# A change to a kernel

A Trainium2 kernel in raw Bass. Each change is traced through the code before it is run; then its result is given, and at the end why.

## The inputs

From the reference program:

~~~python
D_MODEL = 2048
BATCH = 1
SEQ = 256
DEPTH = 2
GRID_W = 64
CTX_LEN = 256
HD = 64
H_A = 8
D_A = H_A * HD
H_B = 12
HKV_B = 4
D_B = H_B * HD
KV_B = HKV_B * HD
H_C = 6
NOPE_C = 128
ROPE_DIM = 64
QK_C = NOPE_C + ROPE_DIM
V_C = 128
D_C = H_C * V_C
Q_LORA = 768
KV_LORA = 512
D_MIX = D_A + D_B + D_C
N_IN = 3 * D_A + D_B + 2 * KV_B + Q_LORA + KV_LORA + ROPE_DIM + D_MIX
NA_ROWS = 8
NA_COLS = 16
SW_WINDOW = 128
SW_BLOCK = 128
Q_BLOCK = 128
ROPE_BASE = 10000.0
ADA_SCALE = 0.5
EPS = 1e-6
NEG_INF = -1e30
DEPTH_2 = 1
N_META = 16
POOL_WIDTH = D_MODEL
POOL_WINDOWS = (2, 4, 8, 16)
N_POOL_GROUPS = len(POOL_WINDOWS)
POOL_GROUP = POOL_WIDTH // N_POOL_GROUPS
CONV_WIDTH = D_MODEL
CONV_K = 3
N_BRANCHES = 2
FFN_HIDDEN = ((8 * D_MODEL // 3 + 255) // 256) * 256
IN_PROJ_WIDTH = POOL_WIDTH + 3 * CONV_WIDTH + N_BRANCHES * D_MODEL
_drawn_inputs = setup_inputs
def setup_inputs(seed=0):
    out = dict(first_inputs(seed))
    for name, value in second_inputs(seed + 1).items():
        if name != "x":
            out[name + "_2"] = value
    return out
def setup_inputs(seed=0):
    import zlib
    import numpy as np
    out = dict(_drawn_inputs(seed))
    spreads = {}
    factors = {'norm_w': 8.0,
     'b_ada': 8.0,
     'qn_a': 8.0,
     'kn_a': 8.0,
     'rpb_a': 8.0,
     'qn_b': 8.0,
     'kn_b': 8.0,
     'sink_b': 8.0,
     'qa_norm': 8.0,
     'kva_norm': 8.0,
     'w_qb': 3.327,
     'qn_c': 8.0,
     'kn_c': 8.0,
     'norm_mix_g_2': 2.993,
     'b_gate_2': 8.0,
     'pool_scale_2': 47.021,
     'norm_ffn_g_2': 20.173,
     'norm_final_g_2': 7.772}
    for name, (base, spread) in spreads.items():
        noise = np.random.default_rng([zlib.crc32(name.encode()), seed]).standard_normal(out[name].shape)
        drawn = base * np.exp(spread * noise) if base else spread * noise
        out[name] = __import__('jax').numpy.asarray(drawn.astype(out[name].dtype))
    for name, factor in factors.items():
        out[name] = (out[name] * factor).astype(out[name].dtype)
    return out
~~~

## The kernel

This version passes the check below. Parts that the changes do not touch are left out, as marked.

~~~python
import concourse.bass as bass
import numpy as np
from concourse import mybir
F32 = mybir.dt.float32
F32R = mybir.dt.float32r
ALU = mybir.AluOpType
ACT = mybir.ActivationFunctionType
AXX = mybir.AxisListType.X
P = 128
D = 2048
DT = D // P
L = 256
DEPTH = 2
HD = 64
H_A, H_B, H_C = 8, 12, 6
NOPE, ROPE = 128, 64
QK_C = NOPE + ROPE
Q_LORA, KV_LORA = 768, 512
GRID_W, NA_COLS, NA_ROWS = 64, 16, 8
SW = 128
META = 16
N2 = META + L
FFN = 5632
FT = FFN // P
WINDOWS = (2, 4, 8, 16)
EPS = 1e-6
NEG = -1e30
BIG = 3e38
CH = 1024
# ... lines 30 to 43 left out
    at, out = 0, {}
# ... lines 45 to 48 left out
CONST, NCONST = table([
    ("ident", P), ("fold", HD), ("band", 5 * P), ("cols", GRID_W), ("cos", 2 * HD), ("sin", 2 * HD), ("mean", 1), ("sum4", 2),
    ("eps", 1)])
PARAM, NPARAM = table([
# ... lines 53 to 59 stand in the diff
        self.sem, self.step, self.n, self.table = nc.alloc_semaphore(name), step, 0, {}
    def up(self, *keys):
        self.n += self.step
        for k in keys:
            self.table[k if isinstance(k, tuple) else (k,)] = self.n
        return self.sem, self.step
    def at(self, *key):
        return self.sem, self.table[key] if Sig.known else 0
    def last(self):
        return self.sem, self.n
class Quiet:
    def then_inc(self, sem, step):
        return self
    def wait_ge(self, sem, n):
        return self
# ... lines 75 to 78 left out
class Group:
    def __init__(self, kind, layer, index, kt, width, cols, n, x, pieces, source, ready=None):
        self.kind, self.layer, self.index, self.kt, self.width, self.cols = kind, layer, index, kt, width, cols
        self.n, self.x, self.pieces, self.source, self.ready = n, x, pieces, source, ready
        self.kpc = CH // width
        self.nch = -(-kt // self.kpc)
        self.base = self.before = self.after = self.id = None
X_KINDS = ("ckv", "cq0", "cq1", "kvb", "qb", "ka", "qa", "va", "wqb", "wkvb")
# ... lines 87 to 100 left out
    for kind, cols, tt in (("ckv", cols_of(ckv, 512), tk), ("cq0", cols_of(cq, 512), tq),
                           ("cq1", cols_of(cq + 512, 256) + hb[8:], tq),
                           ("kvb", cols_of(kb, 256) + cols_of(vb, 256), tk), ("qb", hb[:8], tq),
                           ("ka", cols_of(ka, 512), tk), ("qa", cols_of(qa, 512), tq),
                           ("va", cols_of(va, 512), tk)):
# ... lines 106 to 116 left out
def tail_groups():
    def span(a):
        return [(a, a + 512)]
    mix, ffn = [], []
# ... lines 121 to 129 left out
    for j in range(4):
        mix.append(Group("ga", None, j, DT, 512, span(4 * D + 512 * j), L, "latent", 4, "w_in_2"))
        mix.append(Group("gbr", None, j, DT, 512, span(5 * D + 512 * j), L, "latent", 1, "w_in_2"))
        mix.append(Group("mix", None, j, DT, 512, span(512 * j), L, "conv", 4, "conv_out_w_2",
                         "conv" if j == 0 else None))
    for j in range(4):
        mix.append(Group("wo", None, j, DT, 512, span(512 * j), L, "mixed", 4, "w_o_2", "mixed" if j == 0 else None))
    for g in range(FT // 2):
# ... lines 138 to 144 stand in the diff
        self.kind, self.tile = UNITS[unit]
        self.layer, self.s, self.unit, self.stream, self.qt = layer, s, unit, stream, qt
        self.nk = 256 if stream else 512
        self.k0 = 256 if stream else 0
        self.q0 = 256 * stream + P * qt
# ... lines 150 to 157 left out
class Plan:
# ... lines 159 to 161 left out
        self.queue, self.at, self.left = [], 0, {}
    def add(self, *step):
        self.steps.append(step)
# ... lines 165 to 177 left out
    def gemm(self, groups):
        for _ in self.chunks(groups):
            pass
    def chunks(self, groups, made_before=0):
        for g in groups:
            g.base = 4 * self.turn
            self.turn ^= 1
            g.before, self.owner[g.base] = self.owner[g.base], g
        for g, after in zip(groups, groups[1:] + [None]):
            g.after, g.starts = None, True
            done = 0
            waiting, self.pending = self.pending, []
            made = made_before if g is groups[0] else 0
            for c in range(g.nch):
                if g.ready in ("h", "hn_mix", "hn_ffn", "cq", "y"):
                    upto = min(g.kt, 2 * c + 4)
                    for k in range(made, upto):
                        self.add("make", g, k)
                    made = upto
                if g.kind == "wqb" and (g.index == 1 or g.index == 2 and c == 0):
                    self.add("make_kv", g.layer, 3 * (g.index - 1) + c)
                while len(self.splits) < g.m0 + c + 1 + LEAD and self.at < len(self.queue):
                    self.split()
                if c == g.nch - 1 and after is not None and done == len(waiting):
                    g.after = after
                self.add("chunk", g, c)
                if g.kind in ("wout", "wo", "down") and g.index == 2 and c == 0:
                    self.add("sqrt_table")
                upto = -(-(c + 1) * len(waiting) // g.nch)
                for p in waiting[done:upto]:
                    self.add("evac", *p)
                done = upto
                yield c
            self.pending = [(g, p) for p in range(g.pieces)]
        for g in groups:
            if g.after is not None:
                g.after.starts = False
# ... lines 215 to 221 left out
def make_plan():
    pl = Plan()
    every = []
    layers = [layer_groups(l) for l in range(DEPTH)]
    mix, ffn = tail_groups()
# ... lines 227 to 240 left out
    for _ in range(LEAD):
# ... lines 242 to 247 left out
        for _ in range(n):
# ... lines 249 to 253 left out
    for l, (first, second, third) in enumerate(layers):
# ... lines 255 to 259 left out
        pl.add("barrier", ("gemm", l))
        pl.left[l] = pl.owner
        pl.turn, pl.owner = 0, {0: None, 4: None}
# ... lines 263 to 274 left out
        chunks = pl.chunks(third, 3)
# ... lines 276 to 279 left out
        for _ in chunks:
            pass
        pl.flush()
    pl.add("tail")
# ... lines 284 to 290 stand in the diff
def build(nc, d):
    pl = make_plan()
    S = {}
    def sig(name, step=1):
        S[name] = Sig(nc, name, step)
        return S[name]
    raw_in = [sig(f"raw_in{i}", 16) for i in range(RAW)]
    hi, lo, used, ada_used = sig("hi"), sig("lo"), sig("used"), sig("ada_used")
    a_ev, v_ev, p_ev, e_ev = sig("a_ev"), sig("v_ev"), sig("p_ev"), sig("e_ev")
    scored, turned, valued = sig("scored"), sig("turned"), sig("valued")
    maxed, normed, v_copied, a_copied, exped = (sig(n) for n in ("maxed", "normed", "v_copied", "a_copied", "exped"))
    y_made = sig("y_made")
    param_in, const_in, x_in, meta_in, rope_in = (
        sig(n, 16) for n in ("param_in", "const_in", "x_in", "meta_in", "rope_in"))
    xo_in = {a: sig(f"xo_in{a}", 16) for a in (0, 6, 12)}
# ... lines 306 to 312 stand in the diff
    place = [(nc.sbuf_base + 63) // 64 * 64]
    def region(nbytes):
        at = place[0]
# ... lines 316 to 318 left out
    def sb(name, shape, dt, at):
        return nc.alloc_sbuf_tensor_at("sb_" + name, list(shape), dt, offset=at)
    def own(name, shape, dt=F32):
        return sb(name, shape, dt, region(4 * int(np.prod(shape[1:]))))
    const = own("const", [P, NCONST])
    param = own("param", [P, NPARAM])
# ... lines 325 to 330 left out
    ssq = own("ssq", [P, 8, 8])
    rq = own("rq", [P, 4, 4])
    sk = own("sk", [P, 4])
    rope = own("rope", [P, 4, 2, 2 * HD])
# ... lines 335 to 338 left out
    TB = 2048
    block = region(16 * TB * 2 + 32 * TB + 1024 + 12 * TB)
    HB = 16 * TB
# ... lines 342 to 345 left out
    bias = [sb(f"bias{t}", [P, 9, 256], F32, block + HB + 3 * TB + t * 9 * 1024) for t in range(2)]
    t_at = block + 2 * HB
    T = sb("T", [P, 32, 512], F32, t_at)
# ... lines 349 to 354 left out
    SC = sb("scr", [P, 12, 512], F32, s_at)
# ... lines 356 to 369 left out
    hn_at = block + 2 * FT * N2 * 4
    NH = sb("hn_hi", [P, DT, N2], F32R, hn_at)
    NL = sb("hn_lo", [P, DT, N2], F32R, hn_at + NB)
    t3_at = hn_at + 2 * NB
    res_at = block + 153600 - NB
    assert t3_at + 4 * N2 * 4 <= res_at and block + 5 * NB + 4 * (N2 + 2) * 4 <= hn_at
# ... lines 376 to 383 stand in the diff
        a, b = CONST[name]
        return const[0:rows, a:b]
    def Pm(name, i, n=1):
        a = PARAM[name][0] + i
        return param[:, a:a + n]
    ident = C("ident")
# ... lines 390 to 440 left out
    ada_opens = {8: 0, 20: 1}
    def ada_bank(g):
# ... lines 443 to 449 stand in the diff
                "kvb": (T_KB, Pm("kn_b", l))}
    heads_at = {"qa": (0, 8), "ka": (0, 8), "qb": (0, 8), "cq1": (256, 4), "kvb": (0, 4)}
    rope_kind = {"qb": 0, "cq1": 0, "kvb": 1}
    def squares_of(tag):
        if tag == "x":
            return SC[:, 5, :], [SC[:, 6, :], SC[:, 7, :]], 512, 5, DT
        if tag == 0:
# ... lines 457 to 465 stand in the diff
        return RES[:, k, :] if tag == 1 else RES[:, k, META:]
    def token_tiles(n):
        return [(t, a, min(P, n - a)) for t, a in enumerate(range(0, n, P))]
    def sync_engine(SP):
        SP.dma_start(param[:, :], d["param"]).then_inc(*param_in.up("in"))
        for n, what in enumerate(pl.loads):
            s = n % RAW
            if n >= RAW:
                was = pl.loads[n - RAW]
                if was[0] == "ada":
                    SP.wait_ge(*ada_used.at(was[1], was[2]))
                else:
                    SP.wait_ge(*lo.at(was[0].id, was[1]))
            width = CH
            if what[0] != "ada":
                g, c = what
# ... lines 482 to 489 stand in the diff
        def ada_chunk(g, c, n):
            PE.wait_ge(*raw_in[n % RAW].at(n))
# ... lines 492 to 509 left out
        def mean(tag, buf, first, last, *keys):
            n, bank = squares_of(tag)[2:4]
            for t, a, w in token_tiles(n):
                mm = PE.matmul(PS[0:w, bank, t:t + 1], buf[:, a:a + w], C("mean"), start=first and t == 0, stop=last,
                               skip_group_check=True)
            mm.then_inc(*e_ev.up(*keys))
        def rstd_rows(tag):
            n, bank = squares_of(tag)[2:4]
            PE.wait_ge(*v_ev.at("recip", tag))
            for t, a, w in token_tiles(n):
                mm = PE.matmul(PS[:, bank, a:a + w], ssq[0:w, 0, t:t + 1].to_broadcast([w, P]), ident[0:w, 0:w],
                               start=True, stop=True)
            mm.then_inc(*e_ev.up(("rows", tag)))
        def ready(g, k):
# ... lines 524 to 537 left out
            elif g.ready == "ffn":
                PE.wait_ge(*v_ev.at("ffn", k))
        def banks_left(g):
            for e in drains[g.kind]:
                PE.wait_ge(*{"a": a_ev, "v": v_ev, "p": p_ev}[e].at("free", g.id))
# ... lines 543 to 545 left out
        def chunk(g, c):
            m = g.m0 + c
            s = m % RING
            PE.wait_ge(*lo.at(g.id, c))
# ... lines 550 to 554 left out
            for j, k in enumerate(ks):
                ready(g, k)
                if k == g.kt - 1 and g.after is not None:
# ... lines 558 to 564 stand in the diff
                        xt = slice(P * t, P * t + P)
# ... lines 566 to 571 stand in the diff
                        w = slice(w0 + t * P, w0 + t * P + P)
                        if g.kind == "kpe":
                            PE.matmul(o, whi[:, s, w], xh, start=k == 0, stop=False)
                            mm = PE.matmul(o, whi[:, s, w], xl, start=False, stop=k == g.kt - 1)
                            continue
                        PE.matmul(o, whi[:, s, w], xh, start=k == 0, stop=False)
# ... lines 578 to 583 stand in the diff
                if p == 0:
                    PE.wait_ge(*a_ev.at("kpt", l))
                    for t in range(4):
                        mm = PE.matmul(PS[:, g.base, t * P:t * P + HD], SC[:, 7, t * P:(t + 1) * P], C("fold"), start=True,
                                       stop=True)
                    mm.then_inc(*e_ev.up(("kpt", l)))
            elif g.kind in X_KINDS and g.kind != "va":
# ... lines 591 to 601 left out
                if g.kind in ("wqb", "wkvb"):
                    step = QK_C if g.kind == "wqb" else P
                    for h in range(2):
                        PE.transpose(PS[:, b, h * P:h * P + P], q[:, step * h:step * h + P], ident)
                    mm = PE.transpose(PS[:, b, 2 * P:3 * P], r[:, 0:P], ident)
                else:
# ... lines 608 to 615 stand in the diff
                    PE.wait_ge(*p_ev.at("sq", tag, npool - 1))
                    PE.wait_ge(*v_ev.at("free", before_last(g).id))
                    mean(tag, acc, True, False, ("msq", tag, -1))
                if k >= npool:
                    PE.wait_ge(*a_ev.at("sq", tag, k))
# ... lines 621 to 623 left out
        def attention_left(l, half):
            slots = slots_of(l)
            last = len(slots) - 1
            if half == 0:
                PE.wait_ge(*maxed.at(l, last, 1))
            else:
                PE.wait_ge(*v_copied.at(l, last))
                PE.wait_ge(*a_copied.at(l, last))
                PE.wait_ge(*y_made.at(l, slots[last].unit, slots[last].stream))
                PE.wait_ge(*v_ev.at("ada", 19 if l == 0 else 23))
        def score(l, slots, s):
# ... lines 635 to 644 left out
            if t.kind == "C":
                for h in range(2):
                    head = 2 * t.tile + h
                    PE.matmul(out[h], T[:, T_QN + head, qs], key_nope(head)[:, ks], start=True, stop=True,
                              skip_group_check=True)
# ... lines 650 to 692 left out
        for st in pl.steps:
# ... lines 694 to 705 left out
            elif st[0] == "mean":
                PE.wait_ge(*p_ev.at("sq", "x", DT - 1))
                PE.wait_ge(*const_in.at("in"))
                mean("x", squares_of("x")[0], True, True, ("msq", "x", DT - 1))
            elif st[0] == "layer":
                rstd_rows("x" if st[1] == 0 else 0)
                if st[1] == 0:
                    PE.wait_ge(*v_ev.at("ada", ADA_FIRST - 1))
                    PE.wait_ge(*v_ev.at("rstd", "x"))
                else:
                    PE.wait_ge(*v_ev.at("rstd", 0))
            elif st[0] in ("tail", "ffn"):
# ... lines 718 to 725 stand in the diff
    def o_prior(t):
        if t.stream:
# ... lines 728 to 741 left out
    def scalar_engine(AC):
        def split(m):
# ... lines 744 to 750 left out
            if m >= RING:
                was = pl.splits[m - RING]
                AC.wait_ge(*used.at(was[0].id, was[1]))
# ... lines 754 to 759 left out
        def square(tag, k):
            acc, bufs, n, _, npool = squares_of(tag)
            src = square_source(tag, k)
            if k == 0:
                AC.activation(acc[:, 0:n], src, ACT.Square).then_inc(*a_ev.up(("sq", tag, 0)))
                return
            if k >= 3:
                if k - 2 < npool:
                    AC.wait_ge(*p_ev.at("sq", tag, k - 2))
                else:
                    AC.wait_ge(*e_ev.at("msq", tag, k - 2))
            AC.activation(bufs[k % 2][:, 0:n], src, ACT.Square).then_inc(*a_ev.up(("sq", tag, k)))
        def root(tag):
            n, bank = squares_of(tag)[2:4]
            AC.wait_ge(*e_ev.at("msq", tag, DT - 1))
            full, rest = n // P, n % P
            ins = AC.activation(ssq[:, 0, 0:full], PS[:, bank, 0:full], ACT.Sqrt, bias=C("eps"))
            if rest:
                ins = AC.activation(ssq[0:rest, 0, full:full + 1], PS[0:rest, bank, full:full + 1], ACT.Sqrt,
                                    bias=C("eps", rest))
            ins.then_inc(*a_ev.up(("root", tag)))
        def make_h(l, k):
# ... lines 782 to 789 left out
            AC.wait_ge(*a_ev.last())
            if k == 0 and l:
                AC.wait_ge(*used.at("done", layer_last[l - 1].id))
            AC.activation(HH[:, k, :], SC[:, 3 + i, :], ACT.Copy).then_inc(*a_ev.up(("h", l, k)))
        def make_hn(tag, k):
            n = N2 if tag == "hn_mix" else L
            AC.wait_ge(*v_ev.at("xs", tag, k))
            AC.activation(NH[:, k, 0:n], T2[:, 4 + k % 2, 0:n], ACT.Copy).then_inc(*a_ev.up((tag, k)))
        def evac(g, p):
            l, gid = g.layer, g.id
            if p == 0:
                AC.wait_ge(*used.at("done", gid))
            if g.kind == "z":
# ... lines 803 to 805 left out
                AC.activation(SC[:, 8 + p, 0:g.n], PS[:, g.base + p, 0:g.n], ACT.Silu).then_inc(
# ... lines 807 to 809 left out
            elif g.kind == "va":
                if p < 4:
                    AC.activation(VA[:, p, :], PS[:, g.base + p, :], ACT.Copy).then_inc(
# ... lines 813 to 825 stand in the diff
                    AC.wait_ge(*v_ev.at("zeroed"))
                if k >= 2:
                    AC.wait_ge(*v_ev.at("pooled", k - 2))
                AC.activation(T2[:, 4 * (p % 2), 16 + N2 - g.n:16 + N2], PS[:, g.base + p, 0:g.n], ACT.Copy).then_inc(
                    *a_ev.up(("u", k), *([("free", gid)] if p == 3 else [])))
                AC.wait_ge(*v_ev.at("pool_sum", k))
                AC.activation(PH[:, k, 0:L], T2[:, 4 * (p % 2) + 3, 0:L], ACT.Copy).then_inc(*a_ev.up(("pooled", k)))
            elif g.kind == "gc":
# ... lines 834 to 837 left out
                ins.then_inc(*a_ev.up(("gc", g.index), ("free", gid)))
            elif g.kind == "gb":
                k = 4 * g.index + p
                AC.wait_ge(*v_ev.at("conv_y", k))
                AC.activation(CHI[:, k, 0:L], T3[:, p % 2, 0:L], ACT.Copy).then_inc(*a_ev.up(("conv", k)))
            elif g.kind == "ga":
# ... lines 844 to 846 left out
                AC.activation(T3[:, 2 + p % 2, 0:L], PS[:, g.base + p, 0:L], ACT.Sigmoid,
                              bias=Pm("b_gate", k)).then_inc(
                    *a_ev.up(("ga", k), *([("free", gid)] if p == 3 else [])))
            elif g.kind == "gbr":
                if g.index:
                    AC.wait_ge(*v_ev.at("mix_read", g.index - 1))
                for m in range(4):
                    ins = AC.activation(G4[:, m, 0:L], PS[:, g.base + m, 0:L], ACT.Sigmoid,
                                        bias=Pm("b_gate", DT + 4 * g.index + m))
# ... lines 856 to 870 left out
        def kpe(g, p):
# ... lines 872 to 878 left out
            AC.activation(SC[:, 5, 256 + t * HD:256 + (t + 1) * HD], PS[:, g.base, t * P:t * P + HD], ACT.Square,
                          accum_out=sk[:, t:t + 1]).then_inc(
                *a_ev.up(("sk", l, t), *([("free", g.id)] if t == 3 else [])))
        squared = {}
        def heads(g, p):
            l, nt = g.layer, g.n // P
            if p < nt:
                t = p
                key = (g.id, t)
                sq = SC[:, t % 2, :]
# ... lines 889 to 922 left out
            if t >= 0:
# ... lines 924 to 927 left out
                free = [("free", g.id)] if t == nt - 1 else []
# ... lines 929 to 993 left out
        def att(l, slots, s):
            if 2 <= s < len(slots) + 2:
# ... lines 996 to 998 left out
                if prior is not None:
                    AC.wait_ge(*valued.at(l, prior, t.stream))
                AC.activation(pt_of(t, 1)[:, :, P * t.qt:P * t.qt + P],
                              PS[:, 5, 0:t.nk].rearrange("p (a b) -> p a b", b=P), ACT.Copy).then_inc(
                    *a_copied.up((l, s - 2)))
        for st in pl.steps:
# ... lines 1005 to 1018 left out
            elif st[0] == "layer":
                root("x" if st[1] == 0 else 0)
            elif st[0] == "tail":
                root(1)
# ... lines 1023 to 1029 stand in the diff
                    make_h(g.layer, k)
                elif g.ready == "cq":
                    make_cq(g.layer, k)
# ... lines 1033 to 1061 left out
    def vector_engine(VE):
# ... lines 1063 to 1085 left out
        def rstd(tag, dst):
            n, bank = squares_of(tag)[2:4]
            VE.wait_ge(*a_ev.at("root", tag))
            full, rest = n // P, n % P
            ins = VE.reciprocal(ssq[:, 0, 0:full], ssq[:, 0, 0:full])
            if rest:
                ins = VE.reciprocal(ssq[0:rest, 0, full:full + 1], ssq[0:rest, 0, full:full + 1])
            ins.then_inc(*v_ev.up(("recip", tag)))
            VE.wait_ge(*e_ev.at("rows", tag))
            VE.tensor_copy(dst[:, 0:n], PS[:, bank, 0:n]).then_inc(*v_ev.up(("rstd", tag)))
            VE.wait_ge(*v_ev.last())
# ... lines 1097 to 1103 left out
        def scaled(l, k):
# ... lines 1105 to 1111 left out
        def make_h(l, k):
            if k == 0:
                scaled(l, 0)
            if k + 1 < DT:
                scaled(l, k + 1)
# ... lines 1117 to 1124 stand in the diff
                VE.wait_ge(*v_ev.at(tag, k - 2))
            VE.scalar_tensor_tensor(T2[:, 4 + k % 2, 0:n], RES[:, k, N2 - n:], Pm(wname, k), T2[:, 1, 0:n], ALU.mult,
# ... lines 1127 to 1136 left out
        def evac(g, p):
            l, gid = g.layer, g.id
            if p == 0:
                VE.wait_ge(*used.at("done", gid))
            if g.kind in X_KINDS and g.kind != "va":
                heads(g, p)
            elif g.kind == "wout":
# ... lines 1144 to 1146 left out
                for t in range(1 if l else 2):
                    c = slice(256 * t, 256 * t + 256)
                    o = RES[:, k, META:] if l else T[:, k, c]
# ... lines 1150 to 1162 stand in the diff
                if k == 0:
                    VE.wait_ge(*v_ev.at("hn_mix", DT - 1))
                    for j in range(8):
                        ins = VE.memset(T2[:, j, 0:16], 0.0)
# ... lines 1167 to 1169 left out
                while step < w_:
                    dst = base + 1 + (src - base) % 2
                    a, b = 16 + N2 - g.n + 2 * step - 1, 16 + N2
                    VE.tensor_tensor(T2[:, dst, a:b], T2[:, src, a:b], T2[:, src, a - step:b - step], ALU.add).then_inc(
                        *v_ev.up())
                    VE.wait_ge(*v_ev.last())
                    src, step = dst, step * 2
                VE.scalar_tensor_tensor(T2[:, base + 3, 0:L], T2[:, src, 16 + META:16 + N2], 1.0 / w_,
                                        T2[:, base, 16 + META:16 + N2], ALU.mult, ALU.subtract).then_inc(
                    *v_ev.up(("pool_sum", k)))
                VE.wait_ge(*a_ev.at("pooled", k))
                VE.tensor_tensor(PL[:, k, 0:L], T2[:, base + 3, 0:L], PH[:, k, 0:L].bitcast(F32), ALU.subtract).then_inc(
                    *v_ev.up(("pooled", k)))
            elif g.kind == "ya":
                for m in range(4):
                    k = 4 * g.index + m
                    ins = VE.tensor_scalar(YA[:, k, 0:L], PS[:, g.base + m, 0:L], Pm("pool_scale", k), None, ALU.mult)
                ins.then_inc(*v_ev.up(("ya", g.index), ("free", gid)))
# ... lines 1188 to 1199 left out
                VE.tensor_scalar(Y, CV[:, p, META - 2:N2 - 2], Pm("conv_w", k), None, ALU.mult).then_inc(*v_ev.up())
                for tap in (1, 2):
                    VE.wait_ge(*v_ev.last())
                    VE.scalar_tensor_tensor(Y, CV[:, p, META - 2 + tap:N2 - 2 + tap], Pm("conv_w", DT * tap + k), Y,
                                            ALU.mult, ALU.add).then_inc(*v_ev.up())
# ... lines 1205 to 1238 left out
                VE.tensor_tensor(FL[:, f, 0:L], Y, FH[:, f, 0:L].bitcast(F32), ALU.subtract).then_inc(*v_ev.up(("ffn", f)))
        def heads(g, p):
            l, nt = g.layer, g.n // P
            if p < nt:
                t = p
                key = (g.id, t)
                sq, q, r = SC[:, t % 2, :], SC[:, 2 + t % 3, :], SC[:, 5 + t % 2, :]
# ... lines 1246 to 1327 left out
            if t >= 0:
                key = (g.id, t)
                free = [("free", g.id)] if t == nt - 1 else []
# ... lines 1331 to 1411 left out
        for st in pl.steps:
# ... lines 1413 to 1450 left out
            elif st[0] == "rq":
                VE.tensor_tensor(rq[:, :, 0], rq[:, :, 0], rq[:, :, 1], ALU.add).then_inc(*v_ev.up(("rq_sum", st[1])))
# ... lines 1453 to 1467 stand in the diff
            layer_last[g.layer] = g
    def pool_engine(PO):
        def square(tag, k):
            acc, bufs, n, _, npool = squares_of(tag)
            if 1 <= k < npool:
                PO.wait_ge(*a_ev.at("sq", tag, k))
                if k > 1:
                    PO.wait_ge(*p_ev.last())
                PO.tensor_tensor(acc[:, 0:n], acc[:, 0:n], bufs[k % 2][:, 0:n], ALU.add).then_inc(*p_ev.up(("sq", tag, k)))
        def load_rope(l):
            PO.dma_start(rope[:, :, :, :].rearrange("p a b c -> p (a b c)"), d["rope"][l]).then_inc(*rope_in.up(l))
        def make_rope(l):
            PO.wait_ge(*rope_in.at(l))
            for j, name in enumerate(("cos", "sin")):
                v = rope[:, :, j, :]
                PO.tensor_tensor(v, v, C(name).unsqueeze(1).to_broadcast([P, 4, 2 * HD]), ALU.mult).then_inc(*p_ev.up())
            PO.wait_ge(*p_ev.last())
            for kind, scale in ((0, HD ** -0.5), (2, QK_C ** -0.5)):
                v = rope[:, kind, :, :]
                PO.tensor_scalar(v, v, float(scale), None, ALU.mult).then_inc(*p_ev.up(("rope", l)))
            PO.wait_ge(*p_ev.last())
        def swap(dst, src, n, kind, t, *keys):
            w_ = rope[:, kind, 1, t * HD:(t + 1) * HD].rearrange("p (b c) -> p b c", c=32)
            PO.wait_ge(*p_ev.last())
# ... lines 1492 to 1539 left out
        def load_x(l, a, b):
            n, src = (L, d["x1"]) if l else (2 * L, d["x"])
            PO.dma_start(T[:, 16 + a:16 + b, 0:n], src[:, a:b, 0:n]).then_inc(*xo_in[a].up(l))
        def load_bias(l, t):
            PO.dma_start(bias[t][:, 0:8, :].rearrange("p a b -> p (a b)"), d["bias"][l, t]).then_inc(*bias_in[t].up(l))
            PO.memset(bias[t][:, 8, :], 0.0).then_inc(*p_ev.up())
        def mask_bias(l, t):
            PO.wait_ge(*bias_in[t].at(l))
            v = bias[t][:, 0:8, :].rearrange("p a (b c) -> p (a b) c", c=GRID_W)
            PO.tensor_tensor(v, v, C("cols").unsqueeze(1).to_broadcast([P, 4 * H_A, GRID_W]), ALU.add).then_inc(
                *p_ev.up(("bias", l, t)))
        for st in pl.steps:
            if st[0] == "start":
                PO.memset(cond[:, :, :], 0.0).then_inc(*p_ev.up(("cond0",)))
                PO.dma_start(const[:, :], d["const"]).then_inc(*const_in.up("in"))
                PO.dma_start(T[:, 0:16, :], d["x"]).then_inc(*x_in.up("in"))
# ... lines 1556 to 1560 left out
            elif st[0] == "evac":
# ... lines 1562 to 1564 left out
                    PO.wait_ge(*a_ev.at("z", g.layer, i))
                    PO.dma_start(d["z"][i][:, 0:g.n], SC[:, 8 + p, 0:g.n]).then_inc(*z_out[p].up((g.layer, g.index)))
                elif g.kind == "kpe":
# ... lines 1568 to 1575 stand in the diff
                for i in range(2):
                    load_z(l, i)
                for t in range(2):
# ... lines 1579 to 1588 left out
            elif st[0] == "attended":
                l, slots = st[1:]
                last = slots[-1]
                PO.wait_ge(*valued.at(l, last.unit, last.stream))
# ... lines 1593 to 1599 left out
                else:
                    PO.wait_ge(*y_made.at(l, last.unit, last.stream))
                    PO.dma_start(RES[:, :, 0:META], d["meta"]).then_inc(*meta_in.up("in"))
# ... lines 1603 to 1619 left out
def constants():
    c = np.zeros((P, NCONST), np.float32)
    def put(name, v):
        a, b = CONST[name]
        c[:v.shape[0], a:b] = v
    i = np.arange(P)
    put("ident", np.eye(P, dtype=np.float32))
    put("fold", np.tile(np.eye(HD, dtype=np.float32), (2, 1)))
    q = np.arange(L)
    band = np.where(np.abs(q[:, None] - q[None, :]) <= SW, 0.0, NEG).astype(np.float32)
    b = np.zeros((P, 5 * P), np.float32)
    b[:, 0:P] = band[P:, :P]
    b[:, 2 * P:3 * P] = band[:P, P:]
    put("band", b)
    qc = i % GRID_W
    start = np.clip(qc - NA_COLS // 2, 0, GRID_W - NA_COLS)[:, None]
    kc = np.arange(GRID_W)[None, :]
    put("cols", np.where((kc >= start) & (kc < start + NA_COLS), 0.0, NEG).astype(np.float32))
    t = np.arange(L)
    nf = ROPE // 4
    inv = np.float32(10000.0) ** (-np.arange(nf, dtype=np.float32) / np.float32(nf))
    ar = (t // GRID_W).astype(np.float32)[:, None] * inv
    ac = (t % GRID_W).astype(np.float32)[:, None] * inv
    ang = np.concatenate([ar, ar, ac, ac], axis=-1)
    sign = np.where(np.arange(HD) // 16 % 2 == 0, -1.0, 1.0).astype(np.float32)
    put("cos", np.cos(ang).astype(np.float32).reshape(2, P, HD).transpose(1, 0, 2).reshape(P, 2 * HD))
    put("sin", (np.sin(ang).astype(np.float32) * sign).reshape(2, P, HD).transpose(1, 0, 2).reshape(P, 2 * HD))
    put("mean", np.full((P, 1), 1 / D, np.float32))
    sum4 = np.zeros((P, 2), np.float32)
    for s in range(2):
        sum4[s::32, s] = 1
    put("sum4", sum4)
    put("eps", np.full((P, 1), EPS, np.float32))
    return c
def pack(inputs):
    f = {k: np.asarray(v) for k, v in inputs.items()}
    loads = make_plan().loads
    stream = np.zeros((len(loads), P, CH), np.float32)
# ... lines 1658 to 1660 left out
    for n, what in enumerate(loads):
        if what[0] == "ada":
            g, c = what[1:]
            w = f["w_ada"][g // 12]
            k0, nk, cols, width = 2 * c, 2, [(g % 12 * 512, g % 12 * 512 + 512)], 512
        else:
# ... lines 1667 to 1672 left out
            k0, nk, cols, width = c * g.kpc, min(g.kpc, g.kt - c * g.kpc), g.cols, g.width
        blk = w[k0 * P:(k0 + nk) * P].reshape(nk, P, -1)
        dst = stream[n, :, :nk * width].reshape(P, nk, width)
        at = 0
# ... lines 1677 to 1679 left out
    par = np.zeros((P, NPARAM), np.float32)
    def put(name, v):
        a, b = PARAM[name]
        par[:, a:b] = v
    def cols(v):
        return v.reshape(-1, P).T
    put("b_ada", cols(f["b_ada"]))
    put("norm_w", cols(f["norm_w"]))
    for n in ("qn_a", "kn_a", "qn_b", "kn_b"):
        put(n, np.tile(f[n].T, (2, 1)))
    put("qa_norm", cols(f["qa_norm"]))
    put("kva_norm", cols(f["kva_norm"]))
    for n in ("qn", "kn"):
        put(n + "_n", f[n + "_c"][:, :NOPE].T)
        put(n + "_r", np.tile(f[n + "_c"][:, NOPE:].T, (2, 1)))
    put("sink", np.broadcast_to(f["sink_b"][:, B_ORDER].reshape(1, -1), (P, 2 * H_B)))
    cond = np.stack([f["c"][0], f["c_ctx"]], axis=-1).reshape(DT, P, 2)
    put("cond", cond.transpose(1, 0, 2).reshape(P, -1))
    put("norm_mix", cols(f["norm_mix_g_2"]))
    put("b_gate", cols(f["b_gate_2"]))
# ... lines 1700 to 1706 stand in the diff
    metaT = tokens(f["meta_tokens_2"])
    pad = np.zeros((DEPTH, H_A, 2 * NA_ROWS - 1, 2 * GRID_W - 1), np.float32)
    pad[..., GRID_W - NA_COLS:GRID_W + NA_COLS - 1] = f["rpb_a"]
    bias = np.zeros((DEPTH, 2, 2, GRID_W, H_A, 4, GRID_W), np.float32)
# ... lines 1711 to 1716 left out
    bias = bias.reshape(DEPTH, 2, P, H_A * 256)
    swap = [j + 16 if j % 32 < 16 else j - 16 for j in range(HD)]
    rope = np.zeros((DEPTH, P, 4, 2, 2, HD), np.float32)
    for j, w in enumerate((f["qn_b"], f["kn_b"], f["qn_c"][:, NOPE:], f["kn_c"][:, NOPE:])):
# ... lines 1721 to 1732 stand in the diff
    from concourse.bass_utils import run_bass_kernel_spmd
    nc = bacc.Bacc("TRN2", target_bir_lowering=False, num_devices=1)
    arrays = pack(inputs)
# ... lines 1736 to 1739 stand in the diff
~~~

## The check

Each version is built for the chip and then run in the instruction-level simulator with its race detector on. The run must end, and the outputs must be finite and agree with the reference within bounds. A version can fail by a data race, a semaphore race, a deadlock, NaN or inf, wrong values, a read of memory that it has not written, or a refusal by the build. The simulator fills memory that was never written with NaN and refuses most reads of bytes that still belong to an earlier tile. The race detector takes semaphore waits and drains, with what follows from them, as order. Queue order serves between TensorE's matmuls and transposes, except in the row-tile case below; on another engine it does not order a compute instruction's write after an earlier compute instruction's read, whatever the distance. It also counts as data races, when nothing orders them, two engines on one PSUM bank and 32-partition quadrant, reads included; two matmuls from different row tiles of one tiling mode into one bank and quadrant; and two Pool instructions in which different Q7 cores both read or both write the same 16 partitions, the cores being counted from each operand's start partition. A wait on an engine's compute instruction covers its earlier compute instructions. Most reads of SBUF or PSUM bytes last written under another tensor's name are refused, padding included.

## Change 1, to the kernel above

~~~diff
--- before.py
+++ after.py
@@ -53,7 +53,7 @@
     ("b_ada", 2 * 48), ("norm_w", 2 * DT), ("qn_a", 2), ("kn_a", 2), ("qn_b", 2), ("kn_b", 2),
     ("qa_norm", 2 * 6), ("kva_norm", 2 * 4), ("qn_n", 2), ("qn_r", 2), ("kn_n", 2), ("kn_r", 2),
     ("sink", 2 * H_B), ("cond", 2 * DT), ("norm_mix", DT), ("b_gate", 2 * DT),
-    ("pool_scale", DT), ("conv_w", 3 * DT), ("norm_ffn", DT), ("norm_final", DT)])
+    ("pool_scale", DT), ("conv_w", 3 * DT), ("norm_ffn", DT)])
 class Sig:
     known = False
     def __init__(self, nc, name, step=1):
@@ -138,7 +138,7 @@
         ffn.append(Group("ffn", None, g, DT, 512, [(256 * g, 256 * g + 256), (FFN + 256 * g, FFN + 256 * g + 256)], L,
                          "hn", 2, "w_gate_up_2", "hn_ffn" if g == 0 else None))
     for j in range(4):
-        ffn.append(Group("down", None, j, FT, 512, span(512 * j), L, "ffn", 4, "w_down_2", "ffn" if j == 0 else None))
+        ffn.append(Group("down", None, j, FT, 512, span(512 * j), L, "ffn", 1, "w_down_2", "ffn" if j == 0 else None))
     return mix, ffn
 class Slot:
     def __init__(self, layer, s, unit, stream, qt, streams):
@@ -284,7 +284,10 @@
     pl.gemm(mix)
     pl.flush()
     pl.add("ffn")
-    pl.gemm(ffn)
+    chunks = pl.chunks(ffn)
+    for n, _ in enumerate(chunks):
+        if n == 8 * (FT // 2):
+            pl.add("gain", ffn[FT // 2 - 1])
     pl.flush()
     pl.add("final")
     return pl
@@ -306,7 +309,7 @@
     bias_in = [sig(f"bias_in{t}", 16) for t in range(2)]
     z_out = [sig(f"z_out{m}", 16) for m in range(4)]
     z_in = [sig(f"z_in{m}", 16) for m in range(2)]
-    x_out = sig("x_out", 16)
+    x_out, gain_in = sig("x_out", 16), sig("gain_in", 16)
     out_out = [sig(f"out_out{j}", 16) for j in range(4)]
     by_engine = {"PE": (used, ada_used, e_ev, scored, turned, valued), "AC": (hi, a_ev, a_copied, exped),
                  "VE": (lo, v_ev, maxed, normed, v_copied, y_made), "PO": (p_ev,)}
@@ -376,8 +379,9 @@
     RES = sb("res", [P, DT, N2], F32, res_at)
     T2 = sb("tmp2", [P, 8, N2 + 16], F32, block + 3 * NB)
     T3 = sb("tmp3", [P, 4, N2], F32, t3_at)
-    T4 = sb("tmp4", [P, 4, N2], F32, hn_at)
-    SCALED = sb("scaled", [P, DT, L], F32, hn_at + 4 * N2 * 4)
+    OUT = sb("result", [P, 2, D], F32, hn_at)
+    GAIN = sb("gain", [P, D], F32, hn_at + 8 * D)
+    SQ = sb("sq", [P, 512], F32, hn_at + 12 * D)
     CV = sb("cv", [P, 4, N2 + 2], F32, block + 5 * NB)
     PS = nc.alloc_psum_tensor("ps", [P, 8, 512], F32)
     def C(name, rows=P):
@@ -443,7 +447,7 @@
         return 6 + g % 2 if g < ADA_FIRST else 7
     drains = {"z": "a", "kpe": "a", "ckv": "av", "cq0": "av", "cq1": "av", "kvb": "av", "qb": "av", "ka": "av",
               "qa": "av", "va": "a", "wqb": "av", "wkvb": "av", "wout": "v", "u": "a", "gc": "a", "ya": "v", "v": "v",
-              "gb": "v", "ga": "a", "gbr": "a", "mix": "v", "wo": "v", "ffn": "av", "down": "v"}
+              "gb": "v", "ga": "a", "gbr": "a", "mix": "v", "wo": "v", "ffn": "av", "down": "av"}
     def norm_tiles(l):
         return {"qa": (T_QA, wq[:, 4 * l:4 * l + 1]), "ka": (T_KA, Pm("kn_a", l)),
                 "qb": (T_QB, wq[:, 4 * l + 1:4 * l + 2]), "cq1": (T_QB + 4, wq[:, 4 * l + 1:4 * l + 2]),
@@ -457,9 +461,7 @@
             return SC[:, 5, :], [SC[:, 6, :], SC[:, 7, :]], 512, 3, DT - 4
         if tag == 1:
             return T[:, 0, :], [T[:, 2, :], T[:, 3, :]], N2, 3, DT - 4
-        if tag == "wo":
-            return T2[:, 0, 0:N2], [T2[:, 2, 0:N2], T2[:, 3, 0:N2]], L, 3, DT - 4
-        return T4[:, 0, :], [T4[:, 2, :], T4[:, 3, :]], L, 3, DT - 4
+        return T2[:, 0, 0:N2], [T2[:, 2, 0:N2], T2[:, 3, 0:N2]], L, 3, DT - 4
     def square_source(tag, k):
         if tag == "x" or tag == 0:
             return T[:, k, :]
@@ -482,8 +484,9 @@
                 width = min(g.kpc, g.kt - c * g.kpc) * g.width
             SP.dma_start(raw[:, s, 0:width], d["stream"][n][:, 0:width]).then_inc(*raw_in[s].up(n))
         for j in range(4):
-            SP.wait_ge(*v_ev.at("final", j))
-            SP.dma_start(d["out"][:, 4 * j:4 * j + 4, :], SCALED[:, 4 * j:4 * j + 4, :]).then_inc(*out_out[j].up("out"))
+            t, part = j % 2, slice(1024 * (j // 2), 1024 * (j // 2) + 1024)
+            SP.wait_ge(*(a_ev if t else v_ev).at("final", t, j // 2))
+            SP.dma_start(d["out"][:, t, part], OUT[:, t, part]).then_inc(*out_out[j].up("out"))
         for j in range(4):
             SP.wait_ge(*out_out[j].at("out"))
     def tensor_engine(PE):
@@ -558,7 +561,7 @@
                     banks_free(g.after)
                 w0 = j * g.width
                 xh, xl = parts(g, k)
-                if g.kind in X_KINDS:
+                if g.kind in X_KINDS or g.kind == "down":
                     wh, wl = whi[:, s, w0:w0 + g.width], wlo[:, s, w0:w0 + g.width]
                     for t in range(g.n // P):
                         o = PS[:, g.base + t, 0:g.width]
@@ -566,6 +569,8 @@
                         PE.matmul(o, xh[:, xt], wh, start=k == 0, stop=False)
                         PE.matmul(o, xh[:, xt], wl, start=False, stop=False)
                         mm = PE.matmul(o, xl[:, xt], wh, start=False, stop=k == g.kt - 1)
+                    if g.kind == "down" and k == 0:
+                        residual(g)
                 else:
                     for t in range(g.width // P):
                         o = PS[:, g.base + t, 0:g.n]
@@ -578,6 +583,11 @@
                         PE.matmul(o, whi[:, s, w], xl, start=False, stop=False)
                         mm = PE.matmul(o, wlo[:, s, w], xh, start=False, stop=k == g.kt - 1)
             mm.then_inc(*used.up((g.id, c), *([("done", g.id)] if c == g.nch - 1 else [])))
+        def residual(g):
+            for t in range(2):
+                for i in range(4):
+                    PE.matmul(PS[:, g.base + t, i * P:i * P + P], RES[:, 4 * g.index + i, META + P * t:META + P * t + P],
+                              ident, start=False, stop=False, skip_group_check=True)
         def evac(g, p):
             l = g.layer
             if g.kind == "kpe":
@@ -608,8 +618,8 @@
                     for i in range(2 if g.kind == "kvb" else 4):
                         mm = PE.transpose(PS[:, b, i * P:i * P + P], q[:, i * P:i * P + P], ident)
                 mm.then_inc(*e_ev.up(("pb", *key)))
-            elif g.kind in ("wout", "wo", "down"):
-                tag = {"wout": l, "wo": "wo", "down": "down"}[g.kind]
+            elif g.kind in ("wout", "wo"):
+                tag = {"wout": l, "wo": "wo"}[g.kind]
                 k = 4 * g.index + p
                 acc, bufs, _, bank, npool = squares_of(tag)
                 if k == npool:
@@ -718,8 +728,6 @@
                 tag = 1 if st[0] == "tail" else "wo"
                 rstd_rows(tag)
                 PE.wait_ge(*v_ev.at("rstd", tag))
-            elif st[0] == "final":
-                rstd_rows("down")
             elif st[0] == "barrier":
                 barrier(None, "PE", st[1])
     O_BANK = 6
@@ -813,13 +821,26 @@
                         *a_ev.up(("va", l, p), *([("free", gid)] if p == 3 else [])))
             elif g.kind in X_KINDS:
                 heads(g, p)
-            elif g.kind in ("wout", "wo", "down"):
-                tag = {"wout": l, "wo": "wo", "down": "down"}[g.kind]
+            elif g.kind in ("wout", "wo"):
+                tag = {"wout": l, "wo": "wo"}[g.kind]
                 k = 4 * g.index + p
                 AC.wait_ge(*v_ev.at("x", tag, k))
                 if tag == 1 and k == 0:
                     AC.wait_ge(*meta_in.at("in"))
                 square(tag, k)
+            elif g.kind == "down":
+                for t in range(2):
+                    if t == 1:
+                        AC.wait_ge(*v_ev.at("gained", g.index, 1))
+                    AC.wait_ge(*a_ev.last())
+                    AC.activation(SQ[:, :], PS[:, g.base + t, :], ACT.Square,
+                                  accum_out=ssq[:, 1 + t, g.index:g.index + 1]).then_inc(
+                        *a_ev.up(("square", g.index, t), *([("free", gid)] if t else [])))
+                    if g.index == 3:
+                        AC.wait_ge(*a_ev.last())
+                        AC.wait_ge(*v_ev.at("partial"))
+                        AC.activation(ssq[:, 1 + t, 5:6], ssq[:, 1 + t, 3:4], ACT.Sqrt, bias=ssq[:, 1 + t, 4:5],
+                                      scale=1.0 / D).then_inc(*a_ev.up(("root", "down", t)))
             elif g.kind == "u":
                 k = 4 * g.index + p
                 if k == 0:
@@ -1023,7 +1044,11 @@
             elif st[0] == "ffn":
                 root("wo")
             elif st[0] == "final":
-                root("down")
+                AC.wait_ge(*v_ev.at("recip", "down", 1))
+                for j in range(2):
+                    part = slice(1024 * j, 1024 * j + 1024)
+                    AC.activation(OUT[:, 1, part], OUT[:, 1, part], ACT.Copy, scale=ssq[:, 2, 6:7]).then_inc(
+                        *a_ev.up(("final", 1, j)))
             elif st[0] == "make":
                 g, k = st[1:]
                 if g.ready == "h":
@@ -1117,8 +1142,29 @@
             VE.wait_ge(*a_ev.at("h", l, k))
             VE.tensor_tensor(HL[:, k, :], SC[:, 3 + k % 2, :], HH[:, k, :].bitcast(F32), ALU.subtract).then_inc(
                 *v_ev.up(("h", l, k)))
-        def scaled_out(k):
-            VE.tensor_scalar(SCALED[:, k, :], RES[:, k, META:], Pm("norm_final", k), None, ALU.mult).then_inc(*v_ev.up())
+        def gained(g, t):
+            c = slice(512 * g.index, 512 * g.index + 512)
+            VE.tensor_tensor(OUT[:, t, c], PS[:, g.base + t, :], GAIN[:, c], ALU.mult).then_inc(
+                *v_ev.up(("gained", g.index, t), *([("free", g.id)] if t == 0 else [])))
+        def down(g):
+            if g.index == 0:
+                VE.wait_ge(*gain_in.at("in"))
+            gained(g, 1)
+            VE.wait_ge(*a_ev.at("square", g.index, 0))
+            if g.index == 3:
+                recip_down(0)
+            gained(g, 0)
+            if g.index == 2:
+                VE.wait_ge(*a_ev.at("square", 2, 1))
+                rest = ssq[:, 1:3, 4]
+                VE.tensor_tensor(rest, ssq[:, 1:3, 0], ssq[:, 1:3, 1], ALU.add).then_inc(*v_ev.up())
+                VE.wait_ge(*v_ev.last())
+                VE.tensor_tensor(rest, rest, ssq[:, 1:3, 2], ALU.add).then_inc(*v_ev.up())
+                VE.wait_ge(*v_ev.last())
+                VE.tensor_scalar(rest, rest, 1.0 / D, EPS, ALU.mult, ALU.add).then_inc(*v_ev.up(("partial",)))
+        def recip_down(t):
+            VE.wait_ge(*a_ev.at("root", "down", t))
+            VE.reciprocal(ssq[:, 1 + t, 6:7], ssq[:, 1 + t, 5:6]).then_inc(*v_ev.up(("recip", "down", t)))
         def scaled_hn(tag, k):
             n, wname = (N2, "norm_mix") if tag == "hn_mix" else (L, "norm_ffn")
             if k >= 2:
@@ -1150,13 +1196,12 @@
                     ins = VE.scalar_tensor_tensor(o, PS[:, g.base + p, c], ada[:, 48 * l + 2 * DT + k, t:t + 1],
                                                   T[:, 16 + k, c], ALU.mult, ALU.add)
                 ins.then_inc(*v_ev.up(("x", l, k), *([("free", gid)] if p == 3 else [])))
-            elif g.kind in ("wo", "down"):
+            elif g.kind == "down":
+                down(g)
+            elif g.kind == "wo":
                 k = 4 * g.index + p
                 VE.tensor_tensor(RES[:, k, META:], RES[:, k, META:], PS[:, g.base + p, 0:L], ALU.add).then_inc(
                     *v_ev.up(("x", g.kind, k), *([("free", gid)] if p == 3 else [])))
-                if g.kind == "down" and k < DT - 4:
-                    VE.wait_ge(*v_ev.last())
-                    scaled_out(k)
             elif g.kind == "u":
                 k, w_ = 4 * g.index + p, WINDOWS[g.index]
                 base = 4 * (p % 2)
@@ -1453,15 +1498,11 @@
             elif st[0] == "barrier":
                 barrier(VE, "VE", st[1])
             elif st[0] == "final":
-                VE.wait_ge(*v_ev.at("x", "down", DT - 1))
-                for k in range(DT - 4, DT):
-                    scaled_out(k)
-                VE.wait_ge(*v_ev.last())
-                rstd("down", T4[:, 1, :])
-                for j in range(4):
-                    o = SCALED[:, 4 * j:4 * j + 4, :]
-                    VE.tensor_tensor(o, o, T4[:, 1, 0:L].unsqueeze(1).to_broadcast([P, 4, L]), ALU.mult).then_inc(
-                        *v_ev.up(("final", j)))
+                recip_down(1)
+                for j in range(2):
+                    part = slice(1024 * j, 1024 * j + 1024)
+                    VE.tensor_scalar(OUT[:, 0, part], OUT[:, 0, part], ssq[:, 1, 6:7], None, ALU.mult).then_inc(
+                        *v_ev.up(("final", 0, j)))
     layer_last = [None] * DEPTH
     for g in pl.groups:
         if g.kind == "wout" and g.index == 3:
@@ -1568,8 +1609,11 @@
                     kpe(g, p)
                 elif g.kind in X_KINDS and g.kind != "va":
                     heads(g, p)
-                elif g.kind in ("wout", "wo", "down"):
-                    square({"wout": g.layer, "wo": "wo", "down": "down"}[g.kind], 4 * g.index + p)
+                elif g.kind in ("wout", "wo"):
+                    square({"wout": g.layer, "wo": "wo"}[g.kind], 4 * g.index + p)
+            elif st[0] == "gain":
+                PO.wait_ge(*used.at("done", st[1].id))
+                PO.dma_start(GAIN[:, :], d["gain"]).then_inc(*gain_in.up("in"))
             elif st[0] == "barrier":
                 barrier(PO, "PO", st[1])
                 l = st[1][1]
@@ -1700,7 +1744,6 @@
     put("pool_scale", cols(f["pool_scale_2"]))
     put("conv_w", cols(f["conv_w_2"]))
     put("norm_ffn", cols(f["norm_ffn_g_2"]))
-    put("norm_final", cols(f["norm_final_g_2"]))
     def tokens(x):
         return np.ascontiguousarray(x.T.reshape(DT, P, -1).transpose(1, 0, 2))
     xT = tokens(np.concatenate([f["x"][0], f["ctx"][0]], axis=0))
@@ -1721,12 +1764,13 @@
         rope[:, :, j, 0] = w[:, None, None, :]
         rope[:, :, j, 1] = w[:, swap][:, None, None, :]
     rope = rope.reshape(DEPTH, P, 16 * HD)
-    return {"stream": stream, "x": xT, "meta": metaT, "const": constants(), "param": par, "rope": rope, "bias": bias}
+    return {"stream": stream, "x": xT, "meta": metaT, "const": constants(), "param": par, "rope": rope, "bias": bias,
+            "gain": np.ascontiguousarray(np.broadcast_to(f["norm_final_g_2"].reshape(1, D), (P, D)))}
 def program(nc, arrays):
     d = {n: nc.dram_tensor(f"in_{n}", v.shape, F32, kind="ExternalInput").ap() for n, v in arrays.items()}
     d["z"] = nc.dram_tensor("z_scratch", (DT, P, 512), F32, kind="Internal").ap()
     d["x1"] = nc.dram_tensor("x_scratch", (P, DT, 512), F32, kind="Internal").ap()
-    d["out"] = nc.dram_tensor("out", (P, DT, L), F32, kind="ExternalOutput").ap()
+    d["out"] = nc.dram_tensor("out", (P, 2, D), F32, kind="ExternalOutput").ap()
     build(nc, d)
 def kernel(**inputs):
     import concourse.bacc as bacc
@@ -1736,4 +1780,4 @@
     program(nc, arrays)
     r = run_bass_kernel_spmd(nc, [{f"in_{n}": v for n, v in arrays.items()}], core_ids=[0])
     out = r.results[0]["out"]
-    return np.ascontiguousarray(out.transpose(1, 0, 2).reshape(D, L).T).reshape(1, L, D)
+    return np.ascontiguousarray(out.transpose(1, 0, 2)).reshape(1, L, D)
~~~

### Trace

1. Hunks in order.
- PARAM loses `norm_final`.
- `down` groups go from 4 pieces to 1.
- The plan adds a `gain` step at `n == 8 * (FT // 2)`.
- A `gain_in` semaphore is added (step 16).
- `T4` and `SCALED` are replaced by `OUT`, `GAIN` and `SQ` in the hn region.
- `drains["down"]` becomes "av".
- `squares_of` loses its down case.
- SP stores four parts of `OUT`.
- PE computes `down` with tokens on partitions, plus `residual`.
- PE loses the `down` means and the final rows matmul.
- AC squares two banks per group, takes roots, and scales `OUT[:, 1]`.
- VE gains `gained`, `down` and `recip_down`, and scales `OUT[:, 0]`.
- PO loads `GAIN`.
- The host packs `gain` and unpacks `[P, 2, D]`.

2. Space and aliasing. NB is 16*272*4 = 17408. `OUT` takes hn_at+0..16384, `GAIN` 16384..24576, `SQ` 24576..26624. NH and NL end at 34816, so T3 and RES are untouched. Do earlier readers of NH/NL finish first? These are the ffn matmuls. PO waits `used.at("done", st[1].id)` for ffn[21]. VE and AC wait on `done` of each down group before touching `OUT` and `SQ`. The makers of NH/NL were waited on by PE before its matmuls, so their writes, and VE's reads of NH, are ordered too. Aliasing is sound.

3. Plan counts. Each ffn group has kt 16, kpc 2, nch 8; 22 groups give n = 0..175. n == 176 is chunk 0 of down 0, so `gain` is issued once. Down has kt 44, nch 22. With one waiting piece, `upto` is 1 at c = 0, so the evac of down j comes in chunk 0 of down j+1, and flush issues the last. The generator runs to its end, so the `starts` loop also runs.

4. PE arithmetic. `xh[:, xt]` is [128, 128] stationary and `wh` [128, 512] moving; the output is token by feature in bank base+t, 512 fp32, one bank. For k = 0 `start` sets the bits of all 512 columns before `residual`. There, `RES[:, 4*index+i, META+P*t...]` against `ident` gives RES transposed at columns i*128, added with start=False. Feature 512*index+128*i+p is right. Both operands are fp32 and `skip_group_check` is given. The `mm` used for `used` comes from k = 1 in the same chunk, after the residual. RES was last written by VE in the wo evac, and PE waited on `rstd` "wo", later on v_ev. This is closed.

5. Banks. Can AC and VE meet on one bank? VE does `gained(g, 1)` on base+1 while AC squares base+0. VE then waits `a_ev.at("square", g.index, 0)` before base+0, and AC waits `v_ev.at("gained", g.index, 1)` before base+1. They swap cleanly. The `free` of v sits on `gained(g, 0)`, VE's last access, and that of a on square t = 1. PE waits for both through "av", so the reuse of base by down j+2 is covered.

6. Statistics. AC writes `ssq[:, 1+t, index]`. At index 2 VE waits square(2, 1), which covers the earlier squares, and sums columns 0, 1, 2 into column 4, with `v_ev.last()` between each step. `partial` holds sum/D + EPS. AC's root is sqrt(s3/D + partial), correct. `SQ` overwrites are separated by `AC.wait_ge(*a_ev.last())`. The hidden `sqrt_table` step may write a scratch location; its lines are left out.

7. Could group 3 deadlock? VE: gained(3,1), wait square(3,0), wait root 0, reciprocal 0, gained(3,0). AC: square(3,0), wait `partial` (issued in group 2), root 0, wait gained(3,1), square(3,1), root 1. Nothing AC waits for lies behind VE's wait on root 0. There is no cycle.

8. Final on AC. It waits `v_ev.at("recip", "down", 1)`, which covers gained(j, 1) for every j and its own scalar `ssq[:, 2, 6:7]`. The operands are SBUF, with a per-partition scale. SP waits on `("final", t, j)` before each store of 1024 columns. The host transpose gives token t*128+p. All four parts agree.

9. Final on VE. Is everything it reads ordered? The sequence is:
- reciprocal 0 writes `ssq[:, 1, 6:7]`;
- gained(3,0) writes `OUT[:, 0, 1536:2048]`;
- VE waits root 1;
- reciprocal 1;
- tensor_scalar on columns 0:1024, then 1024:2048, with scalar `ssq[:, 1, 6:7]`.

The only wait in this stretch is `VE.wait_ge(*a_ev.at("root", "down", t))` with t = 1. What does it imply about VE's own work? AC's root 1 comes after AC waits for v_ev at gained(3,1) and `partial`. The greatest v_ev value AC saw is that of gained(3,1), which precedes reciprocal 0 and gained(3,0).

So columns 0:1024 of `OUT[:, 0]` (groups 0 and 1) are covered, since those writes precede gained(3,1), and so is group 2's share. The scalar from reciprocal 0 and columns 1536:2048 from gained(3,0) are not.

10. Does another wait cover it? The removed final block had `VE.wait_ge(*v_ev.at("x", "down", DT - 1))` and `VE.wait_ge(*v_ev.last())`; both went. Neither `recip_down` nor the loop has a wait on v_ev. SP and PE send nothing back to VE here, since no down group follows. The `flush` lines are left out, but the step it queues is this evac.

Is queue order enough on VectorE? The Trainium skill, on the Vector engine, says the DRAIN does not make a same-engine read-after-write safe and that a semaphore is what gives the order. It also reports that one intervening op removed the stale reads in measurements. Here two instructions, reciprocal 1 and the first tensor_scalar, lie between gained(3,0) and its reader, and two lie between reciprocal 0 and the first reader of its scalar. The values would therefore most likely be right, but the detector counts only waits and explicit drains as order. The second tensor_scalar also overwrites columns that gained(3,0) wrote, so write after write is unordered as well.

11. Remaining places. `gained` reads one PSUM and one SBUF input, which is legal. VE waits `gain_in` before the first use of `GAIN`. The `down` removals on PO and PE leave no key waited for and not raised: `("x", "down", …)`, `("msq", "down", …)` and `("rows", "down")` have lost both sides. Semaphore values rise in program order on each engine.

12. Weighing. Arithmetic, banks, aliasing and progress hold. The gap is at VE's final scaling: reciprocal 0 and gained(3,0) are read back with no wait that covers them, on every schedule. The forecast is a data race on `ssq[:, 1, 6:7]`, met first, and on `OUT[:, 0, 1536:2048]`. The doubt is whether the detector accepts a same-engine read behind intervening Vector instructions.

Verdict before the run: it fails with a data race (chance of passing: 27 in 100).

### Result

The version failed with a data race.

~~~text
RaceCondition: Single-core race (core 0)
READ(sb_ssq_57) without proper synchronization with prior op WRITE(sb_ssq_57) which is DVE instruction #2655, but this READ is only synchronized with DVE instructions through #2654.
Prior Instruction I-34249 : DVE Reciprocal wait:S[a_ev]>=773 out=[dt.float32@sb_ssq_57_set+14:[[64, 128], [1, 1]]] in=[dt.float32@sb_ssq_57_set+13:[[64, 128], [1, 1]]]  update:S[v_ev]++1
Current Instruction I-34253 : DVE TensorScalarPtr out=[dt.float32@sb_result_96_set:[[4096, 128], [1, 1024]]] in=[dt.float32@sb_result_96_set:[[4096, 128], [1, 1024]], dt.float32@sb_ssq_57_set+14:[[64, 128], [1, 1]]] op0=AluOpType.mult reverse0=False op1=AluOpType.bypass reverse1=False apply_transpose=False is_tensor_scalar_addr=False is_scalar_tensor_tensor=False is_tensor_tensor_scan=False negate_second_output=False  update:S[v_ev]++1
~~~

## Trying a fix

Step 9 found this. Instruction #2655 is reciprocal 0, writing `ssq[:, 1, 6:7]`, element 14; the first final `tensor_scalar` reads it, covered only through #2654. A wait on `v_ev.last()` after `recip_down(1)` covers it, and step 9's `gained(3,0)` too.

~~~diff
--- before.py
+++ after.py
@@ -1500,4 +1500,5 @@
             elif st[0] == "final":
                 recip_down(1)
+                VE.wait_ge(*v_ev.last())
                 for j in range(2):
                     part = slice(1024 * j, 1024 * j + 1024)
~~~

The wait names the value that reciprocal 1 raises, so every earlier Vector write, including both reciprocals and all columns of `OUT[:, 0]`, precedes both scalings. It adds no increment and cannot deadlock, because reciprocal 1 is already issued and its own wait rests on nothing later. The two scalings use separate columns. What remains is a fault hidden behind this one, in the Scalar engine's final scaling, the stores or the values; the trace found none there. Chance of passing: 88 in 100.

The patched version passed the check.

The run confirms that the one added wait closes the race and that no second fault was hidden behind it in the check; the patched version was not run on a chip. The patch cures the fault with real order. A wait on `("gained", 3, 0)` would have covered both needed writes; `v_ev.last()` also makes the scalings wait for reciprocal 1, whose result they do not read. The whole change is kept, and the code shows no other place to mend.

## Why change 1 failed

The rule, shown by the message, is that VE's queue order does not count as order for a read of VE's own earlier write. The kernel before the change had `VE.wait_ge(*v_ev.last())` in its final block, which the change removed.

On a chip harm is unlikely: the Trainium skill's Vector engine page measured that one intervening op removed the stale read, and here two intervene. That is a measurement, not a guarantee.

The trace in hindsight. The forecast was right. Step 9 decided it: it traced root 1 back to `gained(3,1)` as the newest VE work that AC had seen. Step 10 counted the two instructions in between correctly. The result settles step 12's doubt: intervening Vector instructions do not satisfy the detector. The race on `OUT[:, 0, 1536:2048]` that step 12 also forecast is not in the message, but the code leaves it equally uncovered; the patched version does not have it, since the new wait also covers `gained(3,0)`. Step 6 left the `sqrt_table` lines open and step 10 the `flush` lines; the finding did not depend on their contents.

To carry over. When a rewrite removes an engine's wait on its own semaphore and keeps only a wait on another engine, find the newest own instruction that the other engine had waited for, and check each later own write whose bytes are read or overwritten next, and each later own read whose bytes are overwritten next.
